# A change to a kernel

A Trainium2 kernel in Tile. Each change is traced through the code before it is run; then its result is given, and at the end why.

## The inputs

From the reference program:

~~~python
D_MODEL = 2048
BATCH = 1
SEQ = 256
DEPTH = 1
GLA_HEADS = 4
GLA_DK = D_MODEL // 16
GLA_DV = D_MODEL // 8
GLA_GATE_RANK = 16
GLA_GATE_TAU = 16.0
GLA_CHUNK = 64
CONV_WIDTH = 4
NSA_HEADS = 8
NSA_KV_HEADS = 2
NSA_GROUP = NSA_HEADS // NSA_KV_HEADS
NSA_HEAD_DIM = 128
CMP_BLOCK = 32
CMP_STRIDE = 16
CMP_HIDDEN = 128
SEL_BLOCK = 64
SEL_TOPK = 16
WINDOW = 512
Q_BLOCK = 128
D_FF = -(-8 * D_MODEL // (3 * 256)) * 256
EPS = 1e-6
NEG = -1e30
GLA_QK = GLA_HEADS * GLA_DK
GLA_VW = GLA_HEADS * GLA_DV
GLA_QKV = 2 * GLA_QK + GLA_VW
NSA_QW = NSA_HEADS * NSA_HEAD_DIM
NSA_KVW = NSA_KV_HEADS * NSA_HEAD_DIM
MIX_WIDTH = GLA_VW + NSA_QW
PROJ_SIZES = (GLA_QKV, GLA_GATE_RANK, GLA_VW, NSA_QW, NSA_KVW, NSA_KVW, NSA_KVW, NSA_KVW, NSA_KVW, NSA_KVW, 3 * NSA_HEADS)
PROJ_WIDTH = sum(PROJ_SIZES)
kernel_name = 'hybrid_gla_nsa_block'
_drawn_inputs = setup_inputs
def setup_inputs(seed: int = 0) -> dict:
    key = jax.random.key(seed)
    ks = jax.random.split(key, 22)
    def dense(k, shape, fan_in):
        return jax.random.normal(k, shape, jnp.float32) * fan_in ** -0.5
    def gain(k, d):
        return 1.0 + 0.02 * jax.random.normal(k, (DEPTH, d), jnp.float32)
    dh = NSA_HEAD_DIM
    return {
        'x': jax.random.normal(ks[0], (BATCH, SEQ, D_MODEL), jnp.float32),
        'attn_norm_g': gain(ks[1], D_MODEL),
        'w_in': dense(ks[2], (DEPTH, D_MODEL, PROJ_WIDTH), D_MODEL),
        'gla_conv_w': dense(ks[3], (DEPTH, CONV_WIDTH, GLA_QKV), CONV_WIDTH),
        'gla_gate_w2': dense(ks[4], (DEPTH, GLA_GATE_RANK, GLA_QK), GLA_GATE_RANK),
        'gla_gate_b': 0.02 * jax.random.normal(ks[5], (DEPTH, GLA_QK), jnp.float32),
        'gla_norm_g': gain(ks[6], GLA_DV),
        'nsa_q_norm_g': gain(ks[7], dh),
        'nsa_kc_norm_g': gain(ks[8], dh),
        'nsa_ks_norm_g': gain(ks[9], dh),
        'nsa_kw_norm_g': gain(ks[10], dh),
        'cmp_k_pos': 0.1 * jax.random.normal(ks[11], (DEPTH, CMP_BLOCK, dh), jnp.float32),
        'cmp_k_w1': dense(ks[12], (DEPTH, CMP_BLOCK * dh, CMP_HIDDEN), CMP_BLOCK * dh),
        'cmp_k_w2': dense(ks[13], (DEPTH, CMP_HIDDEN, dh), CMP_HIDDEN),
        'cmp_v_pos': 0.1 * jax.random.normal(ks[14], (DEPTH, CMP_BLOCK, dh), jnp.float32),
        'cmp_v_w1': dense(ks[15], (DEPTH, CMP_BLOCK * dh, CMP_HIDDEN), CMP_BLOCK * dh),
        'cmp_v_w2': dense(ks[16], (DEPTH, CMP_HIDDEN, dh), CMP_HIDDEN),
        'w_out': dense(ks[17], (DEPTH, MIX_WIDTH, D_MODEL), MIX_WIDTH),
        'ffn_norm_g': gain(ks[18], D_MODEL),
        'w_gate': dense(ks[19], (DEPTH, D_MODEL, D_FF), D_MODEL),
        'w_up': dense(ks[20], (DEPTH, D_MODEL, D_FF), D_MODEL),
        'w_down': dense(ks[21], (DEPTH, D_FF, D_MODEL), D_FF),
    }
def setup_inputs(seed=0):
    import zlib
    import numpy as np
    out = dict(_drawn_inputs(seed))
    spreads = {}
    factors = {'attn_norm_g': 4.508,
     'gla_gate_w2': 4.034,
     'gla_gate_b': 187.674,
     'gla_norm_g': 6.426,
     'nsa_q_norm_g': 8.0,
     'nsa_kc_norm_g': 200.0,
     'nsa_ks_norm_g': 8.0,
     'nsa_kw_norm_g': 8.0,
     'cmp_k_pos': 8.0,
     'ffn_norm_g': 13.061,
     'cmp_v_pos': 8.0}
    for name, (base, spread) in spreads.items():
        noise = np.random.default_rng([zlib.crc32(name.encode()), seed]).standard_normal(out[name].shape)
        drawn = base * np.exp(spread * noise) if base else spread * noise
        out[name] = __import__('jax').numpy.asarray(drawn.astype(out[name].dtype))
    for name, factor in factors.items():
        out[name] = (out[name] * factor).astype(out[name].dtype)
    return out
~~~

## The kernel

This version passes the check below. Parts that the changes do not touch are left out, as marked.

~~~python
from contextlib import ExitStack, nullcontext
import concourse.bass as bass
import concourse.tile as tile
from concourse import mybir
from concourse._compat import with_exitstack
from concourse.masks import make_identity
F32 = mybir.dt.float32
F32R = mybir.dt.float32r
BF16 = mybir.dt.bfloat16
AF = mybir.ActivationFunctionType
ALU = mybir.AluOpType
AX = mybir.AxisListType
P = 128
S = 256
NT = S // P
D = 2048
KT = D // P
DFF = 5632
FB = 512
NFB = DFF // FB
EPS = 1e-6
NEG = -1e30
ISQ = 128.0 ** -0.5
NCMP = 15
TAU = 16.0
WARM = (3, 2, 1)
LINE = 256
LEVELS = (0, 1, 2, 4, 8, 16, 32, 64)
NLEV = len(LEVELS)
C_LR, C_GO, C_NQ, C_KC, C_KS, C_KW, C_NG = 2048, 2064, 3088, 4112, 4624, 5136, 5648
@with_exitstack
def kernel_body(
    ctx: ExitStack, tc: tile.TileContext, x, attn_norm_g, w_in, conv_w, gate_w2, gate_b, gla_norm_g,
    q_g, kc_g, ks_g, kw_g, k_pos, k_w1, k_w2, v_pos, v_w1, v_w2, w_out, ffn_norm_g, w_gate, w_up, w_down,
    out,
):
    nc = tc.nc
    act, mm = nc.scalar.activation, nc.tensor.matmul
    TT, TS, STT = nc.vector.tensor_tensor, nc.vector.tensor_scalar, nc.vector.scalar_tensor_tensor
    kp = ctx.enter_context(tc.tile_pool(name="kp", bufs=1))
    gp = ctx.enter_context(tc.tile_pool(name="gp", bufs=1))
    pp = ctx.enter_context(tc.tile_pool(name="pp", bufs=8, space=bass.MemoryType.PSUM))
    wp = tc.alloc_tile_pool(name="wp", bufs=2)
    sp = tc.alloc_tile_pool(name="sp", bufs=1)
    cp = tc.alloc_tile_pool(name="cp", bufs=1)
    n_tiles = [0]
    def slot(pool, tag, bufs, align=None):
        def f(shape, dt=F32):
            n_tiles[0] += 1
            return pool.tile([P] + list(shape), dt, tag=tag, bufs=bufs, name=f"{tag}_{n_tiles[0]}", align_bytes=align)
        return f
    g4, g2, g1, small = slot(gp, "g4", 24, LINE), slot(sp, "g2", 13), slot(sp, "g1", 7), slot(sp, "sm", 12)
    def bank():
        n_tiles[0] += 1
        return pp.tile([P, 512], F32, tag="bank", name=f"bank_{n_tiles[0]}")
    def behind(op):
        return tc.issue_after(op.ins) if op is not None else nullcontext()
    def f32(t):
        return t.bitcast(F32)
    urgent, later = [], []
    def side():
        for queue in (urgent, later):
            while queue:
                try:
                    next(queue[0])
                    return
                except StopIteration:
                    queue.pop(0)
    def drain(queue):
        while queue:
            for _ in queue.pop(0):
                pass
    def drive(mains, pace):
        credit = 0.0
        for m in mains:
            for units in m:
                credit += units
                while credit >= pace:
                    side()
                    credit -= pace
    last = {}
    def weight(tag, nk, w, bufs, dt=F32R):
        n_tiles[0] += 1
        if tag == "raw":
            t = wp.tile([P, 4 * 536], dt, tag=tag, bufs=bufs, name=f"{tag}_{n_tiles[0]}")
            return t[:, :nk * w].rearrange("p (k w) -> p k w", w=w)
        line = LINE // 4
        t = wp.tile([P, 2, 9 * line], dt, tag=tag, bufs=bufs, name=f"{tag}_{n_tiles[0]}", align_bytes=LINE)
        return t[:, :nk, :w]
    def load(src, nk, w):
        r = weight("raw", nk, w, 3, F32)
        last["dma"] = nc.sync.dma_start(r, src)
        return r
    def split(r, nk, w, k0=0, fine=False):
        res = []
        for k in range(k0, nk, 2):
            h, o = weight("hi", 2, w, 4), weight("lo", 2, w, 4)
            for i, n in ((0, 1), (1, 1)) if fine else ((0, 2),):
                act(h[:, i:i + n], r[:, k + i:k + i + n], AF.Copy)
                TT(o[:, i:i + n], r[:, k + i:k + i + n], f32(h[:, i:i + n]), ALU.subtract)
            res += [(h[:, 0], o[:, 0]), (h[:, 1], o[:, 1])]
        return res
    def fetch(mat, k0, nk, c0, w):
        return load(mat[k0 * P:(k0 + nk) * P, c0:c0 + w].rearrange("(k p) w -> p k w", p=P), nk, w)
    xv = x.rearrange("(t p) d -> p t d", p=P)
    NQ = 4
    def load_x(q):
        xt = g4([NT, 512])
        nc.sync.dma_start(xt, xv[:, :, q * 512:(q + 1) * 512])
        return xt
    def small_loads():
        nc.sync.dma_start(rows[0:16, :], ffn_norm_g.rearrange("o (c p) -> (o c) p", p=P))
        for i, a in enumerate((q_g, kc_g, ks_g, kw_g)):
            nc.sync.dma_start(rows[16 + i:17 + i, :], a)
        nc.sync.dma_start(rows2[0:64, :], conv_w.rearrange("o i (c p) -> (o i c) p", p=P))
        nc.sync.dma_start(rows2[64:96, :], k_pos[0])
        nc.sync.dma_start(rows2[96:128, :], v_pos[0])
        nc.sync.dma_start(w2b[0:16, :], gate_w2[0])
        nc.sync.dma_start(w2b[16:17, :], gate_b)
        nc.sync.dma_start(gng, gla_norm_g.to_broadcast([P, 256]))
        nc.sync.dma_start(cw2[:, 0, :], k_w2[0])
        nc.sync.dma_start(cw2[:, 1, :], v_w2[0])
    wi = w_in[0]
    W0 = 528
    rows0, rows, rows2 = g1([P]), g1([P]), g1([P])
    w2b = cp.tile([17, 512], F32, name="w2b")
    gng = cp.tile([P, 256], F32, name="gng")
    cw2 = cp.tile([P, 2, P], F32, name="cw2")
    nc.sync.dma_start(rows0[0:16, :], attn_norm_g.rearrange("o (c p) -> (o c) p", p=P))
    x_sb, first = [g4([NT, 512])], [weight("raw", 4, W0, 3, F32)]
    for c in range(2):
        k = slice(2 * c, 2 * c + 2)
        nc.sync.dma_start(x_sb[0][:, :, c * 256:(c + 1) * 256], xv[:, :, c * 256:(c + 1) * 256])
        nc.sync.dma_start(first[0][:, k], wi[2 * c * P:(2 * c + 2) * P, C_LR:C_LR + W0].rearrange("(k p) w -> p k w", p=P))
    x_sb.append(load_x(1))
    first.append(fetch(wi, 4, 4, C_LR, W0))
    x_sb += [load_x(2), load_x(3)]
    warm = g1([2, P])
    nc.vector.memset(warm, 0.0)
    act(g1([P]), warm[:, 0, :], AF.Silu)
    wb = bank()
    def warm_up(n):
        for _ in range(n):
            mm(wb[:, :256], warm[:, 0, :], warm, start=True, stop=True)
    warm_up(WARM[0])
    ident = kp.tile([P, P], F32, name="ident")
    make_identity(nc, ident)
    mhalf = kp.tile([P, 16], F32, name="mhalf")
    nc.gpsimd.memset(mhalf, -0.5)
    def transpose(o, i, n=P):
        return nc.tensor.transpose(o, i, ident[:n, :n])
    def rsqrt_(o, i):
        nc.gpsimd.tensor_tensor(o, i, mhalf[:i.shape[0], :i.shape[1]], ALU.pow)
    cols = kp.tile([P, 164], F32, name="cols")
    pc = bank()
    have_rows = transpose(pc[:, 0:16], rows0[:16, :], 16)
    have_cols = nc.vector.tensor_copy(cols[:, 0:16], pc[:, 0:16])
# ... lines 158 to 160 left out
    kgain = cp.tile([P, 3], F32, name="kgain")
    def cols_rest():
        for _ in range(8):
            yield
        with behind(last["dma"]):
            small_loads()
        for _ in range(20):
            yield
        pc = bank()
        transpose(pc[:, 0:P], rows2)
        transpose(pc[:, P:P + 20], rows[:20, :], 20)
        nc.vector.tensor_copy(cols[:, 36:164], pc[:, 0:P])
        nc.vector.tensor_copy(cols[:, 16:36], pc[:, P:P + 20])
        TS(kgain, gains[:, 1:4], gains[:, 0:1], None, ALU.mult)
    def flip(src, q, gcol, hi, lo):
        for pair in range(2):
            p = bank()
            for j in range(2):
                k = 2 * pair + j
                for t in range(NT):
                    last["t"] = transpose(p[:, j * S + t * P:j * S + (t + 1) * P], src[:, t, k * P:(k + 1) * P])
                yield
            for part in range(2):
                for j in range(2):
                    k = 2 * pair + j
                    g, v = gcol[:, 4 * q + k:4 * q + k + 1], p[:, j * S:(j + 1) * S]
                    if part == 0:
                        last["a"] = act(hi[:, k, :], v, AF.Copy, scale=g)
                    else:
                        STT(lo[:, k, :], v, g, f32(hi[:, k, :]), ALU.mult, ALU.subtract)
    def squares(src, q, ss):
        for t in range(NT):
            junk = g2([512])
            act(junk, src[:, t, :], AF.Square, accum_out=ss[:, t, q:q + 1])
    def rms(out, ss):
        ms = small([NT])
        nc.vector.tensor_reduce(ms, ss, AX.X, ALU.add)
        TS(ms, ms, 1.0 / D, EPS, ALU.mult, ALU.add)
        rsqrt_(out, ms)
    def chunk(banks, xh, xl, ws, first_, end, parts=((0, 512),), t_first=False):
        order = [(k, t) for k in range(4) for t in range(NT)]
        if t_first:
            order.sort(key=lambda kt: kt[1])
        for k, t in order:
            wh, wl = ws[k]
            for i, (a, m) in enumerate(((xh, wh), (xh, wl), (xl, wh))):
                for (off, w), bk in zip(parts, banks):
                    last["mm"] = mm(
                        bk[t], a[:, k, t * P:(t + 1) * P], m[:, off:off + w],
                        start=(first_ and k == 0 and i == 0), stop=(end and k == 3 and i == 2))
                yield 2
    n_h, n_l = [], []
    def proj(c0, evac, parts=((0, 512),), start=None):
        w = parts[-1][0] + parts[-1][1]
        banks = [[bank()[:, :pw] for _ in range(NT)] for _, pw in parts]
        ws = start(0) if start else None
        for q in range(NQ):
            if not start:
                ws = split(fetch(wi, 4 * q, 4, c0, w), 4, w)
            for i, u in enumerate(chunk(banks, n_h[q], n_l[q], ws, q == 0, q == 3, parts)):
                yield u
                if start and i == 6 and q < 3:
                    with behind(last["mm"] if q == 0 else None):
                        nxt = start(q + 1)
            if start and q < 3:
                ws = nxt
        evac(banks)
    ssx = cp.tile([P, NT, NQ], F32, name="ssx")
    rx = cp.tile([P, NT], F32, name="rx")
    rx2 = cp.tile([P, NT], F32, name="rx2")
    def first_chunk(q):
        hi, lo = g4([4, S], F32R), g4([4, S], F32R)
# ... lines 233 to 244 left out
        for _ in turn:
# ... lines 246 to 257 left out
    lrT = cp.tile([17, S], F32, name="lrT")
    nc.gpsimd.memset(lrT, 1.0)
    gout = [g4([NT, 512]) for _ in range(2)]
    def ev_go(b):
        def f(banks):
            if b == 0:
                lr = small([NT, 16])
                for t in range(NT):
                    TS(lr[:, t, :], banks[0][t][:, 0:16], rx[:, t:t + 1], None, ALU.mult)
            for t in range(NT):
                at = 0
                for bk in banks:
                    src = bk[t][:, 16:] if b == 0 and at == 0 else bk[t]
                    n = src.shape[1]
                    act(gout[b][:, t, at:at + n], src, AF.Silu, scale=rx[:, t:t + 1])
                    at += n
            if b == 0:
                later.append(gla_gate(lr))
        return f
    lmask = cp.tile([P, NLEV, P], F32, name="lmask")
    cneg = cp.tile([P, 2, P], BF16, name="cneg")
    identb = cp.tile([P, P], BF16, name="identb")
    mneg = cp.tile([P, NT, NCMP], F32, name="mneg")
    mone = cp.tile([P, NT, NCMP], F32, name="mone")
    def affine(ap, pattern, base, cm, fill=0.0):
        nc.gpsimd.affine_select(
            out=ap, in_=ap, pattern=pattern, compare_op=ALU.is_ge, fill=fill, base=base, channel_multiplier=cm)
    def constants():
        nc.gpsimd.memset(lmask, ISQ)
        for li, l in enumerate(LEVELS):
            if l == 0:
                affine(lmask[:, li, :], [[-1, P]], 0, 1)
                affine(lmask[:, li, :], [[1, P]], 0, -1)
                continue
            nb = P // (2 * l)
            v = lmask[:, li, :].rearrange("p (b h i) -> p b h i", h=2, i=l)
            nc.gpsimd.memset(v[:, :, 0, :], 0.0)
            affine(v[:, :, 1, :], [[-2 * l, nb], [0, l]], 0, 1)
            affine(v[:, :, 1, :], [[2 * l, nb], [0, l]], l - 1, -1)
        cnegf = g1([2, P])
        nc.gpsimd.memset(cnegf, 0.0)
        affine(cnegf, [[0, 2], [-1, P]], 0, 1, NEG)
        nc.vector.tensor_copy(cneg, cnegf)
        nc.vector.tensor_copy(identb, ident)
        nc.gpsimd.memset(mneg, 0.0)
        affine(mneg, [[P, NT], [-16, NCMP]], -31, 1, NEG)
        nc.gpsimd.memset(mone, 1.0)
        affine(mone, [[P, NT], [-16, NCMP]], -31, 1, 0.0)
# ... lines 306 to 309 left out
        for _ in range(20):
# ... lines 311 to 315 left out
        for _ in range(24):
# ... lines 317 to 328 left out
        for _ in range(4):
# ... lines 330 to 336 left out
    v_sb = [g4([1024]) for _ in range(NT)]
    def turn_pair(src, pair):
        p = bank()
        for j in range(2):
            for t in range(NT):
                c = (2 * pair + j) * P
                transpose(p[:, j * S + t * P:j * S + (t + 1) * P], src[:, t, c:c + P])
            yield
        return p.rearrange("p (j s) -> p j s", j=2)
    def scaled(banks):
        u = g4([NT, 512])
        for t in range(NT):
            act(u[:, t, :], banks[0][t], AF.Copy, scale=rx[:, t:t + 1])
        return u
    def conv(u, ct, dst):
        for _ in range(8):
            yield
        for pair in range(2):
            ps = yield from turn_pair(u, pair)
            y = g2([2, S])
            for c in range(2):
                ch = ct + 2 * pair + c
                TS(y[:, c, :], ps[:, c, :], cw[:, 3, ch:ch + 1], None, ALU.mult)
                for i in range(1, 4):
                    STT(y[:, c, i:], ps[:, c, :S - i], cw[:, 3 - i, ch:ch + 1], y[:, c, i:], ALU.mult, ALU.add)
            yield from dst(pair, y)
    def ev_conv(ct, dst):
        def f(banks):
            urgent.append(conv(scaled(banks), ct, dst))
        return f
    def to_qk(dst):
        def f(pair, y):
            act(dst[:, 2 * pair:2 * pair + 2, :], y, AF.Silu)
            yield
        return f
    def to_v(b):
        def f(pair, y):
            act(y, y, AF.Silu)
            c0 = (4 * b + 2 * pair) * P
            for _ in range(10):
                yield
            p = bank()
            for t in range(NT):
                for c in range(2):
                    transpose(p[:, t * S + c * P:t * S + (c + 1) * P], y[:, c, t * P:(t + 1) * P])
                yield
            for t in range(NT):
                nc.scalar.copy(v_sb[t][:, c0:c0 + 2 * P], p[:, t * S:(t + 1) * S])
# ... lines 385 to 389 left out
        def cut(a, l):
            return a.rearrange("p h (n r i) -> p (h n) r i", r=2, i=l)
# ... lines 392 to 459 left out
    def gla_turn(h, y):
        for _ in range(20):
            yield
        if h % 2 == 0:
            m_h[h // 2], m_l[h // 2] = g4([4, S], F32R), g4([4, S], F32R)
        p = bank()
        for j in range(2):
            for t in range(NT):
                transpose(p[:, j * S + t * P:j * S + (t + 1) * P], y[:, t, j * P:(j + 1) * P])
            yield
        put_mix(h // 2, slice(2 * (h % 2), 2 * (h % 2) + 2), slice(0, S), p.rearrange("p (j s) -> p j s", j=2))
    def in_parts(hi, lo, ps):
        act(hi, ps, AF.Copy)
        TT(lo, ps, f32(hi), ALU.subtract)
    def put_mix(i, js, ts, ps):
        in_parts(m_h[i][:, js, ts], m_l[i][:, js, ts], ps)
    def gla_mix():
# ... lines 477 to 490 left out
        for _ in range(7):
# ... lines 492 to 494 left out
    def ev_kc(banks):
        urgent.append(turn_kc(scaled(banks)))
    def turn_kc(u):
        for _ in range(8):
            yield
        st["uT"] = g4([2, 2, S])
        for pair in range(2):
            ps = yield from turn_pair(u, pair)
            nc.scalar.copy(st["uT"][:, pair], ps)
        later.insert(1 if later else 0, compress())
    def ev_kv(br):
        def f(banks):
            if br == 0:
                for name, shape in (("kh", [2, 2, S]), ("kl", [2, 2, S]), ("vh", [2, NT, S]), ("vl", [2, NT, S])):
                    st[name] = g4(shape, F32R)
            if br == 1:
                gate = st["gate"] = cp.tile([P, NT, 24], F32, name="gate")
            for t in range(NT):
                pv = banks[1][t][:, :S]
                vh = st["vh"][:, br, t, :]
                act(vh, pv, AF.Copy, scale=rx[:, t:t + 1])
                STT(st["vl"][:, br, t, :], pv, rx[:, t:t + 1], f32(vh), ALU.mult, ALU.subtract)
                key_norm(br, t, banks[0][t])
                if br == 1:
                    gt = small([24])
                    TS(gt, banks[1][t][:, S:], rx[:, t:t + 1], -1.0, ALU.mult, ALU.mult)
                    TS(gt, gt, 80.0, None, ALU.min)
                    act(gt, gt, AF.Exp)
                    TS(gt, gt, 1.0, None, ALU.add)
                    nc.vector.reciprocal(gate[:, t, :], gt)
# ... lines 525 to 539 left out
    def key_turn(br, t, kk):
        for _ in range(12):
            yield
        p = bank()
        for h in range(2):
            transpose(p[:, h * P:(h + 1) * P], kk[:, h, :])
        yield
        g, pv = kgain[:, 1 + br:2 + br], p[:, :S].rearrange("p (h s) -> p h s", h=2)
        kh, kl = (st[name][:, br, :, t * P:(t + 1) * P] for name in ("kh", "kl"))
        act(kh, pv, AF.Copy, scale=g)
        STT(kl, pv, g, f32(kh), ALU.mult, ALU.subtract)
    kcm = cp.tile([P, 2 * NCMP], F32, name="kcm")
    vcm = [cp.tile([NCMP, 2, P], F32R, name=f"vcm{i}") for i in range(2)]
    N2 = 2 * NCMP
    def compress():
        uT = st["uT"]
        for w, w1 in enumerate((k_w1, v_w1)):
# ... lines 557 to 575 left out
            for _ in range(6):
                yield
            pt = bank()
            transpose(pt[:, :P], hs)
            hid = g1([32])
            nc.vector.tensor_reduce(hid, pt[:, :P].rearrange("p (g m) -> p m g", g=4), AX.X, ALU.add)
            act(hid, hid, AF.Silu)
            for _ in range(5):
                yield
            pk = bank()
            if w == 0:
                mm(pk[:N2, :P], hid[:, :N2], cw2[:, 0, :], start=True, stop=True)
                ss = small([1])
                junk = g1([P])
                act(junk[:N2], pk[:N2, :P], AF.Square, accum_out=ss[:N2])
                TS(ss[:N2], ss[:N2], 1.0 / 128, EPS, ALU.mult, ALU.add)
                rk = small([1])
                rsqrt_(rk[:N2], ss[:N2])
                kk = g1([P])
                TS(kk[:N2], pk[:N2, :P], rk[:N2], None, ALU.mult)
                for _ in range(25):
                    yield
                pt = bank()
                transpose(pt[:, :N2], kk[:N2, :], N2)
                TS(kcm, pt[:, :N2], kgain[:, 0:1], None, ALU.mult)
            else:
                for h in range(2):
                    mm(pk[:NCMP, h * P:(h + 1) * P], hid[:, h * NCMP:(h + 1) * NCMP], cw2[:, 1, :], start=True, stop=True)
                in_parts(vcm[0], vcm[1], pk[:NCMP, :S].rearrange("p (h d) -> p h d", h=2))
            yield
    nq, sc = {}, {}
    def ev_nq(kv):
        def f(banks):
            ss = small([NT, 4])
            q = g4([NT, 512])
            for t in range(NT):
                for j in range(4):
                    junk = g1([P])
                    act(junk, banks[0][t][:, j * P:(j + 1) * P], AF.Square, accum_out=ss[:, t, j:j + 1])
                nc.vector.tensor_copy(q[:, t, :], banks[0][t])
            s_ = sc[kv] = cp.tile([P, NT, 4], F32, name=f"sc{kv}")
            for t in range(NT):
                TS(s_[:, t, :], ss[:, t, :], rx2[:, t:t + 1], 1.0 / 128, ALU.mult, ALU.mult)
            TS(s_, s_, EPS, None, ALU.add)
            rsqrt_(s_.rearrange("p t h -> p (t h)"), s_.rearrange("p t h -> p (t h)"))
            for t in range(NT):
                TS(s_[:, t, :], s_[:, t, :], rx[:, t:t + 1], ISQ, ALU.mult, ALU.mult)
            urgent.append(turn_q(kv, q))
        return f
    def turn_q(kv, q):
        for _ in range(11):
            yield
        qf, qh, ql = g4([4, S]), g4([4, S], F32R), g4([4, S], F32R)
        for pair in range(2):
            js = slice(2 * pair, 2 * pair + 2)
            ps = yield from turn_pair(q, pair)
            in_parts(qh[:, js], ql[:, js], ps)
            nc.scalar.copy(qf[:, js], ps)
        nq[kv] = qf, qh, ql
    def nsa_scores(kv, t, res):
        ns, tb = (t + 1) * P, slice(t * P, (t + 1) * P)
        scv = sc[kv][:, t, :]
        qf, qh, ql = (a[:, :, tb] for a in nq[kv])
        kh, kl = (st[name][:, :, kv, :ns] for name in ("kh", "kl"))
        gv = st["gate"][:, t, 12 * kv:12 * kv + 12].rearrange("p (h b) -> p b h", b=3)
        pr = [g4([2, 2, ns]) for _ in range(2)] if t else [g4([4, 2, ns])]
        pr = [pr[j // 2][:, j % 2] if t else pr[0][:, j] for j in range(4)]
        mxs, nb, sums = small([4, 2]), small([4, 2]), small([4, 2])
        pc_ = bank()
        for j in range(4):
            p = bank()
            sv = p[:, :2 * ns].rearrange("p (b s) -> p b s", b=2)
            for i, (a, b) in enumerate(((qh, kh), (qh, kl), (ql, kh))):
                mm(sv, a[:, j], b, start=(i == 0), stop=False, skip_group_check=True)
                yield
            mm(sv[:, :, t * P:], identb, cneg, start=False, stop=True, skip_group_check=True)
            mm(pc_[:, j * NCMP:(j + 1) * NCMP], qf[:, j], kcm[:, kv * NCMP:(kv + 1) * NCMP],
               start=True, stop=True)
            yield
            nc.vector.tensor_reduce(mxs[:, j, :], sv, AX.X, ALU.max)
            TS(nb[:, j, :], mxs[:, j, :], scv[:, j:j + 1], -1.0, ALU.mult, ALU.mult)
            for b in range(2):
                act(pr[j][:, b, :], sv[:, b, :], AF.Exp, bias=nb[:, j, b:b + 1], scale=scv[:, j:j + 1],
                    accum_out=sums[:, j, b:b + 1])
        c = small([4, NCMP])
        TT(c, pc_[:, :4 * NCMP].rearrange("p (h n) -> p h n", h=4), scv.unsqueeze(2).to_broadcast([P, 4, NCMP]), ALU.mult)
        TT(c, c, mneg[:, t, :].unsqueeze(1).to_broadcast([P, 4, NCMP]), ALU.add)
        mx = small([4])
        nc.vector.tensor_reduce(mx, c, AX.X, ALU.max)
        TT(c, c, mx.unsqueeze(2).to_broadcast([P, 4, NCMP]), ALU.subtract)
        act(c, c, AF.Exp)
        sm = small([4])
        nc.vector.tensor_reduce(sm, c, AX.X, ALU.add)
        nc.vector.reciprocal(sm, sm)
        TT(sm, sm, gv[:, 0, :], ALU.mult)
        TT(c, c, mone[:, t, :].unsqueeze(1).to_broadcast([P, 4, NCMP]), ALU.mult)
        TT(c, c, sm.unsqueeze(2).to_broadcast([P, 4, NCMP]), ALU.mult)
        rs = small([4, 2])
        nc.vector.reciprocal(rs, sums)
        TT(rs, rs, gv[:, 1:3, :].rearrange("p b h -> p h b"), ALU.mult)
        for j in range(4):
            for b in range(2):
                TS(pr[j][:, b, :], pr[j][:, b, :], rs[:, j, b:b + 1], None, ALU.mult)
        res.update(pr=pr, c=c)
    def nsa_out(kv, t, res):
        pr, c, tb = res["pr"], res["c"], slice(t * P, (t + 1) * P)
        if t == 0:
            m_h[2 + kv], m_l[2 + kv] = g4([4, S], F32R), g4([4, S], F32R)
        todo = [None] + [(b, s_) for b in range(2) for s_ in range(t + 1)]
        pts = []
        def turn(i):
            pt = bank()
            n = P if i else NCMP
            for j in range(4):
                src = pr[j][:, todo[i][0], todo[i][1] * P:(todo[i][1] + 1) * P] if i else c[:, j, :]
                transpose(pt[:n, j * P:(j + 1) * P], src)
                if j % 2:
                    yield
            pts.append((g2([512], F32R)[:n], g2([512], F32R)[:n]))
            in_parts(*pts[i], pt[:n, :])
        po = bank()
        yield from turn(0)
        for i, at in enumerate(todo):
            if i + 1 < len(todo):
                yield from turn(i + 1)
            vh, vl = (st[v][:, at[0], at[1], kv * P:(kv + 1) * P] for v in ("vh", "vl")) if i else (v[:, kv, :] for v in vcm)
            for j, (v, p) in enumerate(((vh, pts[i][0]), (vh, pts[i][1]), (vl, pts[i][0]))):
                mm(po, v, p, start=(i == 0 and j == 0), stop=(i == len(todo) - 1 and j == 2))
                yield
        put_mix(2 + kv, slice(0, 4), tb, po.rearrange("p (j s) -> p j s", j=4))
    def nsa_mix():
        tiles = [(kv, t) for kv in range(2) for t in range(NT)]
        res = {u: {} for u in tiles}
        def ready(u):
            while u[0] not in nq:
                yield
        for i, u in enumerate(tiles):
            yield from ready(u)
            yield from nsa_scores(*u, res[u])
            if i:
                yield from nsa_out(*tiles[i - 1], res[tiles[i - 1]])
        for _ in range(2):
            yield
        yield from nsa_out(*tiles[-1], res[tiles[-1]])
    h_sb = []
    hT_h, hT_l = [], []
    ssh = kp.tile([P, NT, NQ], F32, name="ssh")
    hscale, hback = kp.tile([P, NT], F32, name="hscale"), kp.tile([P, NT], F32, name="hback")
    def w_out_half(half):
        for n in range(4):
            banks = [bank() for _ in range(NT)]
            for c in range(2):
                i = 2 * half + c
                ws = split(fetch(w_out[0], 4 * i, 4, n * 512, 512), 4, 512)
                yield from chunk([banks], m_h[i], m_l[i], ws, c == 0, c == 1)
            for t in range(NT):
                TT(h_sb[n][:, t, :], banks[t], h_sb[n][:, t, :], ALU.add)
            if half:
                hi, lo = g4([4, S], F32R), g4([4, S], F32R)
                hT_h.append(hi)
                hT_l.append(lo)
                urgent.append(turn_h(n, hi, lo))
    PAIRS7 = (0, 2, 4)
    OLD = (1, 3)
    ORDER0 = OLD + (0, 2, 5, 4, 6, 7)
    forms = {}
    turned = set()
    def pair_forms(pair, v):
        f = g2([4, P])
        a0, a1, b0, b1 = v[:, 0, :P], v[:, 0, P:], v[:, 1, :P], v[:, 1, P:]
        TT(f[:, 0], b1, a1, ALU.subtract)
        TT(f[:, 1], f[:, 0], b0, ALU.subtract)
        TT(f[:, 2], b0, b1, ALU.subtract)
        TT(f[:, 3], a0, f[:, 1], ALU.add)
        r = forms[pair] = g4([2, 4, P], F32R)
        in_parts(r[:, 0], r[:, 1], f)
    def turn_h(n, hi, lo):
        for _ in range(4 if n < 3 else 0):
            yield
        squares(h_sb[n], n, ssh)
        if n == 0:
            TS(hback, ssh[:, :, 0], 1.0 / 512, EPS, ALU.mult, ALU.add)
            rsqrt_(hscale, hback)
            TT(hback, hback, hscale, ALU.mult)
        hs = g4([NT, 512])
        for t in range(NT):
            act(hs[:, t, :], h_sb[n][:, t, :], AF.Copy, scale=hscale[:, t:t + 1])
        for pair in range(2):
            p = bank()
            for j in range(2):
                k = 2 * pair + j
                for t in range(NT):
                    transpose(p[:, j * S + t * P:j * S + (t + 1) * P], hs[:, t, k * P:(k + 1) * P])
                yield
            v = g2([2, S])
            for j in range(2):
                k = 2 * pair + j
                g = fg[:, 4 * n + k:4 * n + k + 1]
                act(v[:, j, :], p[:, j * S:(j + 1) * S], AF.Copy, scale=g)
            ks = slice(2 * pair, 2 * pair + 2)
            in_parts(hi[:, ks, :], lo[:, ks, :], v)
            turned.update((4 * n + 2 * pair, 4 * n + 2 * pair + 1))
            if 2 * n + pair in PAIRS7:
                pair_forms(2 * n + pair, v)
    rf = kp.tile([P, NT], F32, name="rf")
    fw = {}
    def ffn_pools():
        nonlocal g2, small, wp
        for pool in (cp, sp, wp):
            pool.release()
        fs = ctx.enter_context(tc.tile_pool(name="fs", bufs=1, reuse_waits="tile"))
        wp = ctx.enter_context(tc.tile_pool(name="fw", bufs=1, reuse_waits="tile"))
        g2, small = slot(fs, "f2", 10), slot(fs, "fm", 4)
        for tag, bufs in (("fhi", 4), ("flo", 4), ("fraw", 3)):
            fw[tag] = slot(wp, tag, bufs, LINE)
    def load4(parts):
        r, at = fw["fraw"]([4, 512]) if fw else weight("raw", 4, 512, 3, F32), 0
        for mat, k0, nk, c0 in parts:
            nc.sync.dma_start(r[:, at:at + nk], mat[k0 * P:(k0 + nk) * P, c0:c0 + 512].rearrange("(k p) w -> p k w", p=P))
            at += nk
        return r
    def parts_of(src):
        n = src.shape[1]
        hi, lo = fw["fhi"]([4, 512], F32R), fw["flo"]([4, 512], F32R)
        in_parts(hi[:, :n], lo[:, :n], src)
        return hi, lo
    def gate_up(fb, aTs, before):
        hi, lo = g4([4, S], F32R), g4([4, S], F32R)
        aTs.append((hi, lo))
        banks = {}
        last7 = max(PAIRS7, key=(ORDER0 if fb == 0 else range(8)).index)
        todo = dict.fromkeys((1, 5, 6, 7), 3 * len(PAIRS7))
        todo.update(dict.fromkeys((2, 3, 4), 3 * len(PAIRS7) + 6 * (8 - len(PAIRS7))))
        todo[8] = 6 * (8 - len(PAIRS7))
        def product(q, a, w, k):
            if q not in banks:
                banks[q] = bank()
                new = True
            else:
                new = False
            for i, (x, m) in enumerate(((a[0], w[0]), (a[0], w[1]), (a[1], w[0]))):
                todo[q] -= 1
                mm(banks[q], x, m[k] if isinstance(m, tuple) else m[:, k], start=new and i == 0, stop=todo[q] == 0)
        def tokens(k, t):
            assert k in turned
            return tuple(x[k // 4][:, k % 4, t * P:(t + 1) * P] for x in (hT_h, hT_l))
        for at, pair in enumerate(ORDER0 if fb == 0 else range(8)):
            if fb == 0 and at == len(OLD):
                ffn_pools()
            a, b = 2 * pair, 2 * pair + 1
            r = load4([(m[0], a, 2, fb * FB) for m in (w_gate, w_up)])
            if pair in PAIRS7:
                w = parts_of(r[:, 0:3])
                s1, s2 = g4([2, 512]), g4([2, 512])
                TT(s1, r[:, 1:3], r[:, 3:4].to_broadcast([P, 2, 512]), ALU.add)
                TT(s2[:, 0], s1[:, 1], r[:, 1], ALU.add)
                TT(s2[:, 1], s2[:, 0], r[:, 0], ALU.add)
                f = [tuple(forms[pair][:, i, j] for i in range(2)) for j in range(4)]
                product(1, tokens(b, 0), w, 1)
                yield 2
                product(2, tokens(a, 0), w, 0)
                yield 2
                product(3, f[3], w, 2)
                yield 2
                w = fw["fhi"]([4, 512], F32R), fw["flo"]([4, 512], F32R)
                in_parts(w[0][:, 0:2], w[1][:, 0:2], s1)
                in_parts(w[0][:, 2:4], w[1][:, 2:4], s2)
                for q, x, k in ((5, f[0], 0), (7, f[2], 1), (6, f[1], 2), (4, tokens(a, 1), 3)):
                    product(q, x, w, k)
                    yield 2
            else:
                w = parts_of(r) if fw else tuple(zip(*split(r, 4, 512)))
                for q, t, m in ((2, 0, 0), (3, 0, 1), (4, 1, 0), (8, 1, 1)):
                    for j in range(2):
                        product(q, tokens(a + j, t), w, 2 * m + j)
                        yield 2
            if pair == last7:
                q1, u, q5u, q7u, q57u = (g2([512]) for _ in range(5))
                act(q1, banks[1], AF.Copy)
                TT(u, banks[6], q1, ALU.add)
                TT(q5u, banks[5], u, ALU.subtract)
                TT(q7u, banks[7], u, ALU.add)
                TT(q57u, banks[5], q7u, ALU.subtract)
                if before is not None:
                    urgent.append(before)
        if fb == 0:
            drain(urgent)
            rms(rf, ssh)
            TT(rf, rf, hback, ALU.mult)
        gs = []
        for t, (g, gq, u_, uq) in enumerate(((q1, 2, q5u, 3), (q7u, 4, q57u, 8))):
            TT(g, banks[gq], g, ALU.add)
            act(g, g, AF.Silu, scale=rf[:, t:t + 1])
            TT(u_, banks[uq], u_, ALU.add)
            STT(g, u_, rf[:, t:t + 1], g, ALU.mult, ALU.mult)
            gs.append(g)
        turns[fb] = turn_act(gs, hi, lo)
    turns = {}
    def turn_act(gs, hi, lo):
        for t in range(NT):
            ts = slice(t * P, (t + 1) * P)
            p = bank()
            for j in range(4):
                transpose(p[:, j * P:(j + 1) * P], gs[t][:, j * P:(j + 1) * P])
                if j % 2:
                    yield
            pv = p.rearrange("p (j s) -> p j s", j=4)
            in_parts(hi[:, :, ts], lo[:, :, ts], pv)
    def down(f0, aTs, last):
        for n in range(4):
            banks = [bank() for _ in range(NT)]
            for f, (ah, al) in enumerate(aTs):
                wh, wl = parts_of(load4([(w_down[0], 4 * (f0 + f), 4, n * 512)]))
                ws = [(wh[:, k], wl[:, k]) for k in range(4)]
                end = f == len(aTs) - 1
                yield from chunk([banks], ah, al, ws, f == 0, end, t_first=last and end)
            for t in range(NT):
                for c in range(0, 512, 256 if last else 512):
                    cs = slice(c, c + (256 if last else 512))
                    TT(h_sb[n][:, t, cs], banks[t][:, cs], h_sb[n][:, t, cs], ALU.add)
                    if last:
                        nc.sync.dma_start(out[t * P:(t + 1) * P, n * 512 + c:n * 512 + c + 256], h_sb[n][:, t, cs])
    drive([proj(C_LR, ev_go(0), ((0, 256), (256, 272)), first_chunk)], 2)
    constants()
    drive([proj(C_GO + 512, ev_go(1)), proj(0, ev_conv(0, to_qk(qT))), proj(512, ev_conv(4, to_qk(kT))),
           proj(1024, ev_conv(8, to_v(0))), proj(1536, ev_conv(12, to_v(1)))], 1.5)
    later.append(gla_mix())
    drive([proj(C_KC, ev_kc), proj(C_KS, ev_kv(0), ((0, 256), (256, 256))),
           proj(C_KW, ev_kv(1), ((0, 256), (256, 280))), proj(C_NQ, ev_nq(0))], 2.5)
    later.append(nsa_mix())
    drive([proj(C_NQ + 512, ev_nq(1))], 2.5)
    h_sb += [load_x(q) for q in range(NQ)]
    drive([w_out_half(0)], 2)
    drain(urgent)
    drain(later)
    drive([w_out_half(1)], 6)
    groups = [range(0, 3), range(3, 6), range(6, 9), range(9, 11)]
    for i, fbs in enumerate(groups):
        aTs = []
        for f in fbs:
            drive([gate_up(f, aTs, turns.get(f - 1) if f > fbs[0] else None)], 2 if f == 0 else 3)
        urgent.append(turns[fbs[-1]])
        drive([down(fbs[0], aTs, i == len(groups) - 1)], 3)
_INS = ['x', 'attn_norm_g', 'w_in', 'gla_conv_w', 'gla_gate_w2', 'gla_gate_b', 'gla_norm_g', 'nsa_q_norm_g',
        'nsa_kc_norm_g', 'nsa_ks_norm_g', 'nsa_kw_norm_g', 'cmp_k_pos', 'cmp_k_w1', 'cmp_k_w2', 'cmp_v_pos',
        'cmp_v_w1', 'cmp_v_w2', 'w_out', 'ffn_norm_g', 'w_gate', 'w_up', 'w_down']
def kernel(**inputs):
    import numpy as _np
    import concourse.bacc as _bacc
    import concourse.tile as _tile
    from concourse import mybir as _mybir
    from concourse.bass_utils import run_bass_kernel_spmd as _run
    nc = _bacc.Bacc("TRN2", target_bir_lowering=False, num_devices=1)
    arrays, args = {}, []
    for name in _INS:
        a = _np.ascontiguousarray(inputs[name])
        if name == 'x':
            a = a.reshape(S, D)
        arrays[f"in_{name}_dram"] = a
        args.append(nc.dram_tensor(f"in_{name}_dram", a.shape, _mybir.dt.from_np(a.dtype), kind="ExternalInput").ap())
    args.append(nc.dram_tensor("out_0_dram", (S, D), _mybir.dt.float32, kind="ExternalOutput").ap())
    with _tile.TileContext(nc) as tc:
        kernel_body(tc, *args)
    r = _run(nc, [arrays], core_ids=[0])
    return r.results[0]["out_0_dram"].reshape(1, S, D)
~~~

## The check

Each version is built for the chip and then run in the instruction-level simulator with its race detector on. The run must end, and the outputs must be finite and agree with the reference within bounds. A version can fail by a data race, a semaphore race, a deadlock, NaN or inf, wrong values, a read of memory that it has not written, or a refusal by the build. The simulator fills memory that was never written with NaN and refuses most reads of bytes that still belong to an earlier tile. Tile gives a tile its slot at its first write; tiles of one tag take their slots in the order in which the code first writes them, while other ready work may be reordered; a deadlock over slots is found when the kernel is built. The race detector takes semaphore waits and drains, with what follows from them, as order. Queue order serves between TensorE's matmuls and transposes, except in the row-tile case below; on another engine it does not order a compute instruction's write after an earlier compute instruction's read, whatever the distance. It also counts as data races, when nothing orders them, two engines on one PSUM bank and 32-partition quadrant, reads included; two matmuls from different row tiles of one tiling mode into one bank and quadrant; and two Pool instructions in which different Q7 cores both read or both write the same 16 partitions, the cores being counted from each operand's start partition. A wait on an engine's compute instruction covers its earlier compute instructions. Most reads of SBUF or PSUM bytes last written under another tensor's name are refused, padding included.

## Change 1, to the kernel above

~~~diff
--- before.py
+++ after.py
@@ -39,10 +39,10 @@
     TT, TS, STT = nc.vector.tensor_tensor, nc.vector.tensor_scalar, nc.vector.scalar_tensor_tensor
     kp = ctx.enter_context(tc.tile_pool(name="kp", bufs=1))
     gp = ctx.enter_context(tc.tile_pool(name="gp", bufs=1))
-    pp = ctx.enter_context(tc.tile_pool(name="pp", bufs=8, space=bass.MemoryType.PSUM))
+    pp = tc.alloc_tile_pool(name="pp", bufs=8, space=bass.MemoryType.PSUM)
+    cp = tc.alloc_tile_pool(name="cp", bufs=1)
+    sp = tc.alloc_tile_pool(name="sp", bufs=1)
     wp = tc.alloc_tile_pool(name="wp", bufs=2)
-    sp = tc.alloc_tile_pool(name="sp", bufs=1)
-    cp = tc.alloc_tile_pool(name="cp", bufs=1)
     n_tiles = [0]
     def slot(pool, tag, bufs, align=None):
         def f(shape, dt=F32):
@@ -735,9 +735,9 @@
                 hT_h.append(hi)
                 hT_l.append(lo)
                 urgent.append(turn_h(n, hi, lo))
-    PAIRS7 = (0, 2, 4)
+    PAIRS7, PAIRS7_0 = (0, 2, 4, 6), (0, 2, 4)
     OLD = (1, 3)
-    ORDER0 = OLD + (0, 2, 5, 4, 6, 7)
+    ORDER0 = OLD + (0, 5, 2, 6, 4, 7)
     forms = {}
     turned = set()
     def pair_forms(pair, v):
@@ -779,122 +779,128 @@
                 pair_forms(2 * n + pair, v)
     rf = kp.tile([P, NT], F32, name="rf")
     fw = {}
-    def ffn_pools():
-        nonlocal g2, small, wp
-        for pool in (cp, sp, wp):
+    def ffn_psum():
+        nonlocal pq
+        pp.release()
+        pq = ctx.enter_context(tc.tile_pool(name="pq", bufs=4, space=bass.MemoryType.PSUM, reuse_waits="tile"))
+    pq = None
+    def two_banks():
+        n_tiles[0] += 1
+        return pq.tile([P, 2, 512], F32, tag="two", name=f"two_{n_tiles[0]}")
+    def ffn_sbuf():
+        nonlocal small
+        for pool in (wp, sp, cp):
             pool.release()
-        fs = ctx.enter_context(tc.tile_pool(name="fs", bufs=1, reuse_waits="tile"))
-        wp = ctx.enter_context(tc.tile_pool(name="fw", bufs=1, reuse_waits="tile"))
-        g2, small = slot(fs, "f2", 10), slot(fs, "fm", 4)
-        for tag, bufs in (("fhi", 4), ("flo", 4), ("fraw", 3)):
-            fw[tag] = slot(wp, tag, bufs, LINE)
+        fp = ctx.enter_context(tc.tile_pool(name="fp", bufs=1, reuse_waits="tile"))
+        for tag, bufs in (("fraw", 3), ("fw", 4), ("fe", 2)):
+            fw[tag] = slot(fp, tag, bufs, LINE)
+        small = slot(fp, "fm", 4)
     def load4(parts):
         r, at = fw["fraw"]([4, 512]) if fw else weight("raw", 4, 512, 3, F32), 0
         for mat, k0, nk, c0 in parts:
             nc.sync.dma_start(r[:, at:at + nk], mat[k0 * P:(k0 + nk) * P, c0:c0 + 512].rearrange("(k p) w -> p k w", p=P))
             at += nk
         return r
-    def parts_of(src):
-        n = src.shape[1]
-        hi, lo = fw["fhi"]([4, 512], F32R), fw["flo"]([4, 512], F32R)
-        in_parts(hi[:, :n], lo[:, :n], src)
-        return hi, lo
+    def parts_of(r, n=4):
+        if not fw:
+            return split(r, n, 512)
+        w = fw["fw"]([2, 4, 512], F32R)
+        in_parts(w[:, 0, :n], w[:, 1, :n], r[:, :n])
+        return [(w[:, 0, k], w[:, 1, k]) for k in range(n)]
+    BANKS = {1: ("a", 0), 6: ("a", 1), 7: ("b", 0), 5: ("b", 1), 2: ("c", 0), 3: ("c", 1), 4: ("d", 0), 8: ("d", 1)}
     def gate_up(fb, aTs, before):
         hi, lo = g4([4, S], F32R), g4([4, S], F32R)
         aTs.append((hi, lo))
+        order, sevens = (ORDER0, PAIRS7_0) if fb == 0 else (range(8), PAIRS7)
+        last7 = max(sevens, key=order.index)
+        n7, n8 = 3 * len(sevens), 6 * (8 - len(sevens))
+        total = {q: (0 if q == 8 else n7) + (n8 if q in (2, 3, 4, 8) else 0) for q in BANKS}
+        done = dict.fromkeys(BANKS, 0)
         banks = {}
-        last7 = max(PAIRS7, key=(ORDER0 if fb == 0 else range(8)).index)
-        todo = dict.fromkeys((1, 5, 6, 7), 3 * len(PAIRS7))
-        todo.update(dict.fromkeys((2, 3, 4), 3 * len(PAIRS7) + 6 * (8 - len(PAIRS7))))
-        todo[8] = 6 * (8 - len(PAIRS7))
-        def product(q, a, w, k):
-            if q not in banks:
-                banks[q] = bank()
-                new = True
-            else:
-                new = False
-            for i, (x, m) in enumerate(((a[0], w[0]), (a[0], w[1]), (a[1], w[0]))):
-                todo[q] -= 1
-                mm(banks[q], x, m[k] if isinstance(m, tuple) else m[:, k], start=new and i == 0, stop=todo[q] == 0)
+        def bank_of(q):
+            name, i = BANKS[q]
+            if name not in banks:
+                banks[name] = two_banks()
+            return banks[name][:, i]
+        def product(q, a, w):
+            for x, m in ((a[0], w[0]), (a[0], w[1]), (a[1], w[0])):
+                done[q] += 1
+                mm(bank_of(q), x, m, start=done[q] == 1, stop=done[q] == total[q])
         def tokens(k, t):
             assert k in turned
             return tuple(x[k // 4][:, k % 4, t * P:(t + 1) * P] for x in (hT_h, hT_l))
-        for at, pair in enumerate(ORDER0 if fb == 0 else range(8)):
+        for at, pair in enumerate(order):
             if fb == 0 and at == len(OLD):
-                ffn_pools()
+                ffn_sbuf()
             a, b = 2 * pair, 2 * pair + 1
             r = load4([(m[0], a, 2, fb * FB) for m in (w_gate, w_up)])
-            if pair in PAIRS7:
-                w = parts_of(r[:, 0:3])
-                s1, s2 = g4([2, 512]), g4([2, 512])
-                TT(s1, r[:, 1:3], r[:, 3:4].to_broadcast([P, 2, 512]), ALU.add)
-                TT(s2[:, 0], s1[:, 1], r[:, 1], ALU.add)
-                TT(s2[:, 1], s2[:, 0], r[:, 0], ALU.add)
+            if pair in sevens:
+                w = parts_of(r, 3)
                 f = [tuple(forms[pair][:, i, j] for i in range(2)) for j in range(4)]
-                product(1, tokens(b, 0), w, 1)
-                yield 2
-                product(2, tokens(a, 0), w, 0)
-                yield 2
-                product(3, f[3], w, 2)
-                yield 2
-                w = fw["fhi"]([4, 512], F32R), fw["flo"]([4, 512], F32R)
-                in_parts(w[0][:, 0:2], w[1][:, 0:2], s1)
-                in_parts(w[0][:, 2:4], w[1][:, 2:4], s2)
-                for q, x, k in ((5, f[0], 0), (7, f[2], 1), (6, f[1], 2), (4, tokens(a, 1), 3)):
-                    product(q, x, w, k)
+                for q, x, k in ((1, tokens(b, 0), 1), (2, tokens(a, 0), 0), (3, f[3], 2)):
+                    product(q, x, w[k])
+                    yield 2
+                TT(r[:, 2], r[:, 2], r[:, 3], ALU.add)
+                TT(r[:, 3], r[:, 3], r[:, 1], ALU.add)
+                TT(r[:, 1], r[:, 1], r[:, 2], ALU.add)
+                TT(r[:, 0], r[:, 0], r[:, 1], ALU.add)
+                w = parts_of(r)
+                for q, x, k in ((5, f[0], 3), (7, f[2], 2), (6, f[1], 1), (4, tokens(a, 1), 0)):
+                    product(q, x, w[k])
                     yield 2
             else:
-                w = parts_of(r) if fw else tuple(zip(*split(r, 4, 512)))
+                w = parts_of(r)
                 for q, t, m in ((2, 0, 0), (3, 0, 1), (4, 1, 0), (8, 1, 1)):
                     for j in range(2):
-                        product(q, tokens(a + j, t), w, 2 * m + j)
+                        product(q, tokens(a + j, t), w[2 * m + j])
                         yield 2
             if pair == last7:
-                q1, u, q5u, q7u, q57u = (g2([512]) for _ in range(5))
-                act(q1, banks[1], AF.Copy)
-                TT(u, banks[6], q1, ALU.add)
-                TT(q5u, banks[5], u, ALU.subtract)
-                TT(q7u, banks[7], u, ALU.add)
-                TT(q57u, banks[5], q7u, ALU.subtract)
+                e = fw["fe"]([5, 512])
+                act(e[:, 1], bank_of(1), AF.Copy)
+                TT(e[:, 0], bank_of(6), e[:, 1], ALU.add)
+                TT(e[:, 3], bank_of(7), e[:, 0], ALU.add)
+                TT(e[:, 2:5:2], bank_of(5).unsqueeze(1).to_broadcast([P, 2, 512]), e[:, 0:4:3], ALU.subtract)
                 if before is not None:
                     urgent.append(before)
+        drain(urgent)
         if fb == 0:
-            drain(urgent)
             rms(rf, ssh)
             TT(rf, rf, hback, ALU.mult)
-        gs = []
-        for t, (g, gq, u_, uq) in enumerate(((q1, 2, q5u, 3), (q7u, 4, q57u, 8))):
-            TT(g, banks[gq], g, ALU.add)
+        for t, name in enumerate("cd"):
+            g = e[:, 1 + 2 * t]
+            TT(e[:, 1 + 2 * t:3 + 2 * t], banks[name], e[:, 1 + 2 * t:3 + 2 * t], ALU.add)
             act(g, g, AF.Silu, scale=rf[:, t:t + 1])
-            TT(u_, banks[uq], u_, ALU.add)
-            STT(g, u_, rf[:, t:t + 1], g, ALU.mult, ALU.mult)
-            gs.append(g)
-        turns[fb] = turn_act(gs, hi, lo)
-    turns = {}
-    def turn_act(gs, hi, lo):
+            STT(g, e[:, 2 + 2 * t], rf[:, t:t + 1], g, ALU.mult, ALU.mult)
+        turns[fb] = turn_act(fb, e, hi, lo)
+    turns, acts = {}, set()
+    def turn_act(fb, e, hi, lo):
+        p = two_banks()
         for t in range(NT):
-            ts = slice(t * P, (t + 1) * P)
-            p = bank()
             for j in range(4):
-                transpose(p[:, j * P:(j + 1) * P], gs[t][:, j * P:(j + 1) * P])
+                transpose(p[:, t, j * P:(j + 1) * P], e[:, 1 + 2 * t, j * P:(j + 1) * P])
                 if j % 2:
                     yield
-            pv = p.rearrange("p (j s) -> p j s", j=4)
-            in_parts(hi[:, :, ts], lo[:, :, ts], pv)
+        hi, lo = (x.rearrange("p j (t s) -> p t j s", t=NT) for x in (hi, lo))
+        pv = p.rearrange("p t (j s) -> p t j s", j=4)
+        act(hi, pv, AF.Copy)
+        TT(lo, pv, f32(hi), ALU.subtract)
+        acts.add(fb)
     def down(f0, aTs, last):
         for n in range(4):
-            banks = [bank() for _ in range(NT)]
+            two = two_banks()
             for f, (ah, al) in enumerate(aTs):
-                wh, wl = parts_of(load4([(w_down[0], 4 * (f0 + f), 4, n * 512)]))
-                ws = [(wh[:, k], wl[:, k]) for k in range(4)]
+                assert f0 + f in acts
+                ws = parts_of(load4([(w_down[0], 4 * (f0 + f), 4, n * 512)]))
                 end = f == len(aTs) - 1
-                yield from chunk([banks], ah, al, ws, f == 0, end, t_first=last and end)
-            for t in range(NT):
-                for c in range(0, 512, 256 if last else 512):
-                    cs = slice(c, c + (256 if last else 512))
-                    TT(h_sb[n][:, t, cs], banks[t][:, cs], h_sb[n][:, t, cs], ALU.add)
-                    if last:
-                        nc.sync.dma_start(out[t * P:(t + 1) * P, n * 512 + c:n * 512 + c + 256], h_sb[n][:, t, cs])
+                yield from chunk([[two[:, t] for t in range(NT)]], ah, al, ws, f == 0, end, t_first=last and end)
+            if not last:
+                TT(h_sb[n], two, h_sb[n], ALU.add)
+                continue
+            for t in range(NT):
+                for c in range(0, 512, 256):
+                    cs = slice(c, c + 256)
+                    TT(h_sb[n][:, t, cs], two[:, t, cs], h_sb[n][:, t, cs], ALU.add)
+                    nc.sync.dma_start(out[t * P:(t + 1) * P, n * 512 + c:n * 512 + c + 256], h_sb[n][:, t, cs])
     drive([proj(C_LR, ev_go(0), ((0, 256), (256, 272)), first_chunk)], 2)
     constants()
     drive([proj(C_GO + 512, ev_go(1)), proj(0, ev_conv(0, to_qk(qT))), proj(512, ev_conv(4, to_qk(kT))),
@@ -909,7 +915,9 @@
     drain(urgent)
     drain(later)
     drive([w_out_half(1)], 6)
-    groups = [range(0, 3), range(3, 6), range(6, 9), range(9, 11)]
+    drain(urgent)
+    ffn_psum()
+    groups = [range(0, 2), range(2, 4), range(4, 6), range(6, 8), range(8, 11)]
     for i, fbs in enumerate(groups):
         aTs = []
         for f in fbs:
~~~

### Trace

1. Hunks in order.
 - Pools: `pp` moves from `ctx` to `alloc_tile_pool`. The SBUF stack order becomes cp, sp, wp instead of wp, sp, cp.
 - `PAIRS7` gains pair 6; `PAIRS7_0` keeps 0, 2, 4 for block 0; `ORDER0` is permuted.
 - `ffn_pools` splits into `ffn_psum` (pp to `pq`, four slots of [2,512]) and `ffn_sbuf` (one pool `fp` with tags fraw 3, fw 4, fe 2, fm 4).
 - `parts_of` returns a list of pairs, through `split` before `fw` is filled.
 - `gate_up`: products go to halves of tiles a, b, c, d; weight sums are made in place in `r`; the results go to one tile `e` of [5,512].
 - `turn_act` uses one two-bank tile and evacuates once; `down` uses one two-bank tile.
 - Main: `drain(urgent)` and `ffn_psum()` follow `w_out_half(1)`; groups become 2,2,2,2,3.

2. Pools. Is the release order still a stack? SBUF is allocated cp, sp, wp and released `for pool in (wp, sp, cp)`, top first. `pp` is the only PSUM pool and is released before `pq` opens. It was allocated before cp and released while cp lives, but in another memory. `fp` enters `ctx` after `pq`, so closing is last-in first-out.

3. Space, first phase.
 - kp: 512+64+672+4*32=1376, padded to 1536 before gp. gp: 24*4096=98304, giving 99840.
 - Printed cp tiles: 12800. sp: 13*2048+7*1024+12*256=36864. wp: 3*8576+8*4608=62592, plus a 128-byte pad after raw.
 - The sum is 212224 against about 208 KiB. Left-out lines may add cp tiles, so the true total is not formable here.
 - What can the reorder add? With the printed tiles cp ends at 112640 = 440*256 and sp at 149504 = 584*256, so wp starts aligned as before. The growth on these lines is zero.
 - FFN phase: fraw 24576, fw 4*16384=65536, fe 2*10240=20480, total 110592 plus fm. The old f2, fhi, flo and fraw gave the same 110592.

4. PSUM space. One tile of `pq` is 2*512*4=4096 bytes, two banks; four slots make all 8 banks. Each matmul writes `banks[name][:, i]`, 512 fp32 in one bank. The Trainium skill's PSUM page says a starting matmul clears bits over its whole 2 KiB bank and only that bank, so the start for q=3 cannot disturb q=2 in the other half of c.

5. Old closures after release. Does anything still use `bank()` or sp's `g2`? `turn_h` uses both. All four are appended during `w_out_half(1)`, and `drain(urgent)` exhausts them before `ffn_psum()`; `later` was drained before. `gate_up`, `turn_act` and `down` contain neither name. `rms` calls `small` in block 0 after `ffn_sbuf` has rebound it through `nonlocal small`. `rf`, `hback`, `ssh` and `ident` are in kp.

6. Block 0, order (1,3,0,5,2,6,4,7).
 - Trips 0 and 1: `fw` is empty, so raw comes from wp and `split(r, 4, 512)` yields four (hi, lo) pairs. Products 2, 3, 4, 8 read w[0..3], and every matmul is emitted before `ffn_sbuf()` at `at == 2`. `reuse_waits="tile"` leaves the waits to the new tiles.
 - `assert k in turned`: the drain made all 16 members.
 - `last7` is pair 4 at index 6. `fw` is filled by then, so `fe` exists.

7. Start and stop counts. Block 0: n7=9, n8=30. q=1, 5, 6, 7 receive 3 pairs times 3 matmuls = 9. q=2, 3, 4 receive 9+5*6=39. q=8 receives 30. Later blocks: n7=12, n8=24; q=2 gets 12+24=36 and q=8 gets 24. Stops meet the last matmul of each. In range(8) order `last7` is 6, and only pair 7 follows, writing c and d alone. Thus a and b are complete when `e` reads them.

8. Weight sums in place. With r=(ga,gb,ua,ub): r2=ua+ub; r3=ub+gb; r1=gb+ua+ub; r0=the sum of all. The old operands were product 5 gb+ub, 7 ua+ub, 6 gb+ua+ub, 4 all. The new indices 3, 2, 1, 0 match. Are originals lost for products 1, 2, 3? `parts_of(r, 3)` copied slices 0 to 2 first; the ScalarE reads against the later VectorE writes are same-tile hazards that Tile orders with semaphores. Each in-place output has exactly its input's pattern, not a shifted one. Only slices 0 to 2 of the first `w` are read, so the unwritten fourth is never touched.

9. Pair 6 forms: `turn_h(3)` at pair 0 gives 2*3+0=6, in `PAIRS7`, so `forms[6]` is written before block 1. g4 live during the FFN: h_sb 4, hT 8, forms 4 = 16; with three activation pairs 22 of 24. During `turn_h(3)`: m tiles 4 + 4 + 8 + 1 + 4 = 21. No slot cycle.

10. The `e` tile. e1=b1; e0=b6+e1; e3=b7+e0. `e[:, 2:5:2]` is slots 2 and 4, `e[:, 0:4:3]` is slots 0 and 3: e2=b5-u, e4=b5-(b7+u), the old q5u and q57u. The outputs are disjoint from the inputs, and there is one PSUM input. Then c=(b2,b3) is added to e1, e2 and d=(b4,b8) to e3, e4, which matches the old tuple (q1,2,q5u,3),(q7u,4,q57u,8). Every slot is written before it is read.

11. PSUM slot order in block 1. Pair 0 first-writes a, c, b, d, taking all four slots. Can the pending turn demand a fifth? `before` is appended only after `e` has read a and b, so its tile takes a freed slot, independent of c and d. `drain(urgent)` finishes it. Block 2's a then waits on reads already emitted. `fe` has two slots: e(1) is written while e(0) awaits transposing, and e(2) comes after e(0) is done.

12. `turn_act` operands. hi viewed as p t j s has steps 128, 256, 1: three free dimensions, the same rank that `cut` uses and the three-dimensional form the DVE page names for tensor_tensor. The source is PSUM, the output SBUF. Both readers of p are chained by `f32(hi)`, so ScalarE and VectorE do not share a bank at once. Transposes touch p's own banks, and each region (t, j) is written once.

13. `down`, group (0,1). Is block 1 in `acts` when f=1 asserts? The chunk for f=0 yields 24 times 2 = 48 units; at pace 3 that is sixteen `side()` calls. `turn_act` has four yields, and the fifth call finishes it and adds 1. That is enough. Groups of (2,3), (4,5), (6,7) repeat it; in (8,9,10) block 10 is needed only at the third chunk, after 32 calls. In the assert order hi and lo are written before the matmuls that read them.

14. `down` evacuation. `TT(h_sb[n], two, h_sb[n])` is [P,2,512] throughout with one PSUM input. In the last group t=0 finishes first in bank 0 and t=1 in bank 1; VectorE reading bank 0 beside PE on bank 1 is a different bank. All 2048 columns and both token tiles are stored.

15. Weighing. No fault is found on printed lines. The riskiest access is the f=1 matmul of a two-block group reading `hi`, closed by the side calls and `assert f0 + f in acts`. Second is the PSUM re-pooling, closed by `drain(urgent)` before `ffn_psum()` and `reuse_waits="tile"`. What remains is builder acceptance of `pp` leaving before SBUF pools, and the tight first-phase space with left-out cp tiles. The forecast is a pass.

Verdict before the run: it passes the check (chance of passing: 85 in 100).

### Result

The version passed the check.

## Why change 1 passed

A near version read memory that it had not written, or went out of bounds:

~~~text
RuntimeError: Attempt to read data for sbuf tensor g4_1138_8244 (id: 936) accessed memory that's potentially conflicting with
  - g4_986_6628 (line 50, id: 812)
~~~

From that version to this one:

~~~diff
--- before.py
+++ after.py
@@ -863,4 +863,5 @@
                 if before is not None:
                     urgent.append(before)
+        drain(urgent)
         if fb == 0:
             rms(rf, ssh)
@@ -871,7 +872,7 @@
             act(g, g, AF.Silu, scale=rf[:, t:t + 1])
             STT(g, e[:, 2 + 2 * t], rf[:, t:t + 1], g, ALU.mult, ALU.mult)
-        turns[fb] = turn_act(e, hi, lo)
-    turns = {}
-    def turn_act(e, hi, lo):
+        turns[fb] = turn_act(fb, e, hi, lo)
+    turns, acts = {}, set()
+    def turn_act(fb, e, hi, lo):
         p = two_banks()
         for t in range(NT):
@@ -884,8 +885,10 @@
         act(hi, pv, AF.Copy)
         TT(lo, pv, f32(hi), ALU.subtract)
+        acts.add(fb)
     def down(f0, aTs, last):
         for n in range(4):
             two = two_banks()
             for f, (ah, al) in enumerate(aTs):
+                assert f0 + f in acts
                 ws = parts_of(load4([(w_down[0], 4 * (f0 + f), 4, n * 512)]))
                 end = f == len(aTs) - 1
@@ -915,5 +918,5 @@
     drain(urgent)
     ffn_psum()
-    groups = [range(f, min(f + 2, NFB)) for f in range(0, NFB, 2)]
+    groups = [range(0, 2), range(2, 4), range(4, 6), range(6, 8), range(8, 11)]
     for i, fbs in enumerate(groups):
         aTs = []
~~~

The tightest place is the emission order between `turn_act`, which writes the `hi` and `lo` tiles of a block, and the `chunk` in `down` that reads them. The last block's turn of each group is only queued by `urgent.append(turns[fbs[-1]])`, and `down` then starts at once.

With two blocks, chunk f=0 yields 24 times 2 units. At pace 3 that is sixteen `side()` calls. `turn_act` has four yields, so the fifth call runs its evacuation before chunk f=1 reads the tiles. In the group 8, 9, 10, block 10 is read after 96 units, 32 calls.

The near version's `range(f, min(f + 2, NFB))` ends with a group of block 10 alone. Its first chunk reads that block's tiles before `side()` has been called on the queued turn, so the matmul precedes the write in the program. Tile had nothing to order it after, and the slot still held an older g4 tile. The message, which names `g4_1138_8244` against `g4_986_6628`, fits this; that the first is block 10's `hi` is likely.

The new `groups` line removes the group of one. `assert f0 + f in acts` would stop the build if a turn were late. The rule comes from the check and the message: most reads of bytes still belonging to an earlier tile are refused.

On a chip. No chip run of this version is shown, and a pass in the simulator leaves that open.

The trace in hindsight. Step 13 decided it: its sixteen calls, four yields and 32 calls for block 10 recount correctly, and step 15 ranks that read as the riskiest. It does not spell out that a group of one block would fail, which is what the near version shows. Step 3 rested partly on left-out lines for the pool `cp`; its printed sum of 212224 against about 208 KiB recounts. The result settles the two doubts left in step 15: the build accepted `pp.release()` before the SBUF pools, and the first phase fits.

To carry over. When blocks are regrouped and a producer generator is only queued for interleaving, count the side calls before the first read in every group, the shortest and last included, against the producer's yields plus one.
